# A change to a kernel

A Trainium2 kernel in raw Bass. Each change is traced through the code before it is run; then its result is given, and at the end why.

## The inputs

From the reference program:

~~~python
D_MODEL = 1024
BATCH = 1
SEQ = 256
DEPTH = 2
WINDOWS = (128, 512, 2048)
DILATIONS = (1, 4, 16)
N_GROUPS = 3
HEADS_PER_GROUP = 8
HEAD_DIM = 128
N_ATTN_HEADS = N_GROUPS * HEADS_PER_GROUP
ATTN_OUT_WIDTH = HEADS_PER_GROUP * HEAD_DIM
QKV_WIDTH = N_GROUPS * 3 * HEADS_PER_GROUP * HEAD_DIM
NUM_BUCKETS = 32
MAX_DISTANCE = 2048
LRU_WIDTH = D_MODEL
LRU_BLOCKS = 4
LRU_BLOCK_WIDTH = LRU_WIDTH // LRU_BLOCKS
LRU_CONV_WIDTH = 4
LRU_C = 8.0
D_FF = 3 * D_MODEL
FFN_CONV_WIDTH = 3
RMS_EPS = 1e-6
NEG_INF = -1e30
N_ATTN_LAYERS = (DEPTH + 1) // 2
N_LRU_LAYERS = DEPTH // 2
DEPTH_2 = 1
CTX_LEN = 256
GRID_W = 64
N_HEADS_GDN = 4
N_HEADS_RET = 4
W_GDN = N_HEADS_GDN * HEAD_DIM
W_RET = N_HEADS_RET * HEAD_DIM
MIX_WIDTH = W_GDN + W_RET
IN_COLS = 4 * W_GDN + 4 * N_HEADS_GDN + 4 * W_RET
CONV_K = 5
CHUNK = 64
D_FF_2 = ((8 * D_MODEL + 3 * 256 - 1) // (3 * 256)) * 256
ROPE_THETA = 10000.0
ROPE_SEQ_PAIRS = 16
ROPE_ROW_PAIRS = 24
ROPE_COL_PAIRS = 24
NORM_EPS = 1e-6
def setup_inputs(seed=0):
    out = dict(first_inputs(seed))
    for name, value in second_inputs(seed + 1).items():
        if name != "x":
            out[name + "_2"] = value
    return out
def setup_inputs(seed=0):
    import zlib
    import numpy as np
    out = dict(_drawn_inputs(seed))
    spreads = {}
    factors = {'lru_ga_b': 8.0,
     'lru_gx_b': 8.0,
     'ada_b_2': 3.05,
     'norm_mix_g_2': 3.425,
     'norm_ffn_g_2': 3.069,
     'gdn_a_log_2': 3.271,
     'gdn_norm_g_2': 8.0,
     'ret_norm_g_2': 6.952}
    for name, (base, spread) in spreads.items():
        noise = np.random.default_rng([zlib.crc32(name.encode()), seed]).standard_normal(out[name].shape)
        drawn = base * np.exp(spread * noise) if base else spread * noise
        out[name] = jnp.asarray(drawn.astype(out[name].dtype))
    for name, factor in factors.items():
        out[name] = (out[name] * factor).astype(out[name].dtype)
    return out
~~~

## The kernel

This version passes the check below. Parts that the changes do not touch are left out, as marked.

~~~python
from contextlib import ExitStack
import numpy as np
import concourse.bass as bass
from concourse import mybir
F32 = mybir.dt.float32
F32R = mybir.dt.float32r
ALU = mybir.AluOpType
ACT = mybir.ActivationFunctionType
AX = mybir.AxisListType
P = 128
D = 1024
KT = D // P
TT = 2
S = TT * P
# ... lines 15 to 19 left out
HEADS = 8
# ... lines 21 to 33 left out
BLK = 16
# ... lines 35 to 47 left out
C_LE, C_GE, C_GT, C_LT, C_ONE, C_ID = range(6)
C_LEVEL = 6
NCONST = 6 + 2 * LEVELS + 1
# ... lines 51 to 78 left out
def build_program(nc, A, out):
    ctx = ExitStack()
    with ctx:
# ... lines 82 to 84 left out
        def S_(name):
            if name not in sems:
                sems[name] = ctx.enter_context(nc.semaphore(name))
            return sems[name]
# ... lines 89 to 96 left out
        cst = sb("cst", [P, 6, P])
        modT = sb("modT", [P, 48, 2])
        small = sb("small", [P, 192])
        smallp = sb("smallp", [P, 64])
        tmpc = sb("tmpc", [P, 40])
        arena_space = nc.sbuf_tensor("arena", [P, ARENA], F32)
        arena = arena_space.__enter__()
        arena_space.__exit__(None, None, None)
        sb("below_parts", [P, PARTS_AT])
        parts = ctx.enter_context(nc.sbuf_tensor("parts", [P, NPARTS, 2, D + S], F32R))
        sb("below_hall", [P, 2048])
        hall = ctx.enter_context(nc.sbuf_tensor("hall", [P, 2, 2, KT, S], F32R))
        hparts = hall[:, 1]
        ps = ctx.enter_context(nc.psum_tensor("ps", [P, 8, 512], F32))
        table = nc.dram_tensor("distance_tables", [HEADS, GROUPS * WLEN], F32)
        matrices = nc.dram_tensor("matrices", [2, P, TT2, H4, P], F32)
        block_inverses = nc.dram_tensor("block_inverses", [NB, TT2 * H4, 2, BLK, BLK], F32)
        ident = cst[:, C_ID, :]
        def region(start, *shape):
            n = int(np.prod(shape))
            assert start + n <= ARENA, (start, shape)
            v = arena[:, start:start + n]
            if len(shape) == 1:
                return v
            names = "abcd"[:len(shape)]
            return v.rearrange(f"p ({' '.join(names)}) -> p {' '.join(names)}",
                               **{k: m for k, m in zip(names, shape)})
        def pcol(name, i=0, n=1):
            return par[:, PC[name] + i:PC[name] + i + n]
        xn = region(0, TT, D)
        hT = region(2048, KT, S)
        QKb = [region(3072 * b, GROUPS, 4, S) for b in range(2)]
        V = region(6144, TT, GROUPS, 4, P)
        L = [region(9216 + 1152 * b, GROUPS, 384) for b in range(2)]
        PT = region(11520, 9, P)
        bias = region(20992, HEADS, GROUPS, S)
        oT = region(31232, HEADS, S)
        onehot, wtab, negm = (region(9216 + 1152 * n, GROUPS, WLEN) for n in range(3))
        relb = region(12672, 24)
        aT = region(4096, FT, S)
        u = [region(10240 + 1024 * b, 4, S) for b in range(2)]
        gl = [region(12288 + 512 * b, 2, S) for b in range(2)]
        up_sum = [region(2048 + 1024 * b, 4, S) for b in range(2)]
        xc = region(4096, KT, S)
        gb = region(6144, KT, S)
        tr = region(8192, KT, S)
        ti = region(10240, KT, S)
        av = region(2048, KT, S)
        th = region(25088, KT, S)
        mu = region(0, KT, S)
        lT = region(8192, KT, S)
        lgw = region(20992, 2, 4, 2, S)
        def mm(o, l, r, start, stop):
            return nc.tensor.matmul(o, l, r, start=start, stop=stop)
        def landed(pe, chunk):
            i = POSITION[chunk]
            pe.wait_ge(S_(f"landed{i % NS}"), 16 * (i // NS + (i % NS > 0)))
            return ring[:, i % NS, :]
        def chunk_done(eng, chunk):
            eng.wait_ge(S_("chunk_used"), POSITION[chunk] + 1)
# ... lines 157 to 162 stand in the diff
                self.ready(act, t)
                nc.scalar.activation(xn[:, t, :], self.src[:, t, :], ACT.Square,
                                     accum_out=small[:, self.col + t:self.col + t + 1]).then_inc(S_("norm_squared"), 1)
# ... lines 166 to 173 stand in the diff
                for t in range(TT):
                    self.square(act, t)
            def vector_scale(self, dve):
                for t in range(TT):
                    self.scale(dve, t)
            def tensor(self, pe, rows=range(TT)):
                for t in rows:
# ... lines 181 to 187 stand in the diff
                for b in banks:
                    if which == 0:
                        eng.wait_ge(S_("norm_transposed"), KT // 2 * self.index + b + 1)
                        for k in (2 * b, 2 * b + 1):
                            last = nc.scalar.activation(self.into[:, 0, k, :], ps[:, self.banks[b], (k % 2) * S:(k % 2 + 1) * S], ACT.Identity,
                                                        scale=self.gain(k), bias=self.shift(k) if self.shift else 0.0)
                        last.then_inc(S_("norm_out_scalar"), 1)
                    else:
                        eng.wait_ge(S_("norm_out_scalar"), KT // 2 * self.index + b + 1)
                        for k in (2 * b, 2 * b + 1):
                            src = ps[:, self.banks[b], (k % 2) * S:(k % 2 + 1) * S]
                            if self.shift:
                                last = nc.vector.tensor_scalar(self.dst[:, k, :], src, self.gain(k), self.shift(k), ALU.mult, ALU.add)
                            else:
                                last = nc.vector.scalar_tensor_tensor(self.into[:, 1, k, :], src, self.gain(k), self.into[:, 0, k, :],
                                                                      ALU.mult, ALU.subtract)
                        if self.shift:
                            last.then_inc(S_("shifted"), 1)
                            eng.wait_ge(S_("shifted"), KT // 2 * self.shifted_before + b + 1)
                            last = nc.vector.tensor_tensor(self.into[:, 1, 2 * b:2 * b + 2, :], self.dst[:, 2 * b:2 * b + 2, :],
                                                           self.into[:, 0, 2 * b:2 * b + 2, :], ALU.subtract)
                        last.then_inc(S_("norm_out_vector"), 1)
            def bank_done(self, eng, b):
                eng.wait_ge(S_("norm_out_vector"), KT // 2 * self.index + b + 1)
            def done(self, eng):
                eng.wait_ge(S_("norm_out_scalar"), KT // 2 * (self.index + 1))
                eng.wait_ge(S_("norm_out_vector"), KT // 2 * (self.index + 1))
        def rstd(pool, name, index, col):
            for t in range(TT):
                pool.wait_ge(S_(name + "_squared"), TT * index + t + 1)
                c = slice(col + t, col + t + 1)
                nc.gpsimd.tensor_scalar(smallp[:, 32 + col + t:33 + col + t], small[:, c], 1.0 / D, EPS, ALU.mult, ALU.add).then_inc(S_("pool_step"), 1)
                pool_steps[0] += 1
                pool.wait_ge(S_("pool_step"), pool_steps[0])
                nc.gpsimd.tensor_tensor(smallp[:, c], smallp[:, 32 + col + t:33 + col + t], smallp[:, 31:32], ALU.pow).then_inc(S_(name + "_rstd"), 1)
        pool_steps = [0]
        UNITS = []
        units_split = {"high": 0, "low": 0}
        ahead = []
        def high_weights(act, n):
            chunk, weights, inputs, ready = UNITS[n]
            if POSITION[chunk] == 0:
                act.wait_ge(S_(f"first_chunk{n}"), 16)
            elif UNITS[n - 1][0] != chunk:
                landed(act, chunk)
            if n >= NPARTS:
                act.wait_ge(S_("parts_used"), n - NPARTS + 1)
            return nc.scalar.activation(unit_weights(n, 0, weights), weights, ACT.Copy)
        def low_weights(dve, n):
            weights = UNITS[n][1]
            return nc.vector.tensor_tensor(unit_weights(n, 1, weights), weights, unit_weights(n, 0, weights), ALU.subtract)
        def high_ahead(act, n):
            high_weights(act, n).then_inc(S_("high_ahead"), 1)
            ahead.append(n)
        def low_ahead(dve, n):
            dve.wait_ge(S_("high_ahead"), ahead.index(n) + 1)
            low_weights(dve, n)
        def high_parts(act, end):
            for n in range(units_split["high"], end):
# ... lines 247 to 249 left out
                if inputs is not None:
# ... lines 251 to 254 left out
        def low_parts(dve, end):
            for n in range(units_split["low"], end):
                _, weights, inputs, _ = UNITS[n]
# ... lines 258 to 260 left out
                if inputs is not None:
# ... lines 262 to 269 left out
        class SplitUp:
# ... lines 271 to 280 left out
            def bank(self, j):
                return 4 * ((j + self.last_low) % 2)
            def scalar(self, act, j):
                self.done(act, j)
                b = self.bank(j)
                nc.scalar.activation(up_sum[j % 2], ps[:, b:b + 4, S:2 * S], ACT.Copy).then_inc(S_("up_half"), 1)
            def vector(self, dve, j):
                dve.wait_ge(S_("up_half"), self.summed + j + 1)
                b = self.bank(j)
# ... lines 290 to 292 left out
            def tensor(self, pe, norm):
                for j in range(len(self.chunks)):
                    if j >= 2:
                        self.sum_ready(pe, j - 2)
                    for n in range(4):
                        u = self.first + 4 * j + n
                        b = self.bank(j) + n
                        pe.wait_ge(S_("low_parts"), u + 1)
                        for k in range(KT):
                            if j == 0 and n == 0 and k % 2 == 0:
                                norm.bank_done(pe, k // 2)
# ... lines 304 to 311 left out
        class SplitAttention:
# ... lines 313 to 327 left out
            def tensor(self, pe, i, banks, norm):
                for n in range(4):
# ... lines 330 to 332 left out
                    if i == 0:
                        norm.bank_done(pe, n)
# ... lines 335 to 355 left out
        class SplitLru:
# ... lines 357 to 366 left out
            def tensor(self, pe, i, norm=None):
                for n in range(4):
                    u = self.first + 4 * i + n
                    pe.wait_ge(S_("low_parts"), u + 1)
                    for k in range(KT):
                        if norm and n == 0 and k % 2 == 0:
                            norm.bank_done(pe, k // 2)
# ... lines 374 to 380 left out
        class SplitHeads:
# ... lines 382 to 388 left out
            def unit(self, pe, n, norm=None):
# ... lines 390 to 392 left out
                for k in range(KT):
                    if norm and k % 2 == 0:
                        norm.bank_done(pe, k // 2)
# ... lines 396 to 429 left out
        class SplitProjection:
            def __init__(self, number, chunks, src, tiles, ready):
                self.number, self.tiles = number, tiles
                self.first = len(UNITS)
                for kk in range(tiles):
                    c = chunks[kk // 4]
                    UNITS.append((c, slot(c)[:, kk % 4 * D:(kk % 4 + 1) * D], src[:, kk, :], lambda e, kk=kk: ready(e, kk)))
# ... lines 437 to 471 left out
        class Residual:
            def __init__(self, index, col, gain, product, normed=True, gain_ready=None):
                self.index, self.col, self.gain, self.normed, self.gain_ready = index, col, gain, normed, gain_ready
# ... lines 475 to 483 left out
            def gained(self, dve, t):
                if t == 0:
                    self.gain_ready(dve)
                if self.normed:
                    dve.wait_ge(S_("out_squared"), TT * self.index + t + 1)
# ... lines 489 to 493 left out
            def add(self, dve, t):
                if self.normed:
                    c = slice(self.col + t, self.col + t + 1)
                    dve.wait_ge(S_("out_rstd"), TT * self.index + t + 1)
                dve.wait_ge(S_("out_gained"), TT * self.index + t + 1)
                if self.normed:
                    last = nc.vector.scalar_tensor_tensor(x[:, t, :], xn[:, t, :], smallp[:, c], x[:, t, :], ALU.mult, ALU.add)
# ... lines 501 to 503 left out
            def pool(self, pool):
                rstd(pool, "out", self.index, self.col)
# ... lines 506 to 509 left out
            def x_ready(self, eng, t):
                eng.wait_ge(S_("out_x"), TT * self.index + t + 1)
# ... lines 512 to 527 left out
        LATENT = tuple(range(TT, 2 * TT))
# ... lines 529 to 585 left out
        rqT = region(15360, H4, S)
# ... lines 587 to 612 left out
        TRANS_BANK = {"kn": (0, 1, 2, 3), "knT": (0, 1, 2, 3), "v": (4, 5, 6, 7), "qn": (6, 7), "qnT": (4, 5),
                      "rkT": (2, 3, 4, 5), "rqT": (6, 7)}
        TRANS = [(what, t) for what in TRANS_BANK for t in (range(TT2) if len(TRANS_BANK[what]) == TT2 else LATENT)]
        ON_VECTOR = ("kn", "qn")
        def turned_bank(n):
            what, t = TRANS[n]
            banks = TRANS_BANK[what]
            return banks[t - (TT2 - len(banks))]
        def trans_done(eng, what, t):
            mine = what in ON_VECTOR
            n = TRANS.index((what, t))
            eng.wait_ge(S_("trans_v" if mine else "trans_a"), sum((w in ON_VECTOR) == mine for w, _ in TRANS[:n + 1]))
        def B4(b):
            return ps[:, b, :].rearrange("p (h d) -> p h d", h=H4)
        NORMED = [n for n, (what, t) in enumerate(TRANS) if what in ON_VECTOR]
        def length_at(n):
            what, t = TRANS[n]
# ... lines 630 to 652 left out
        def _(sp):
            sp.dma_start(x[:, :, :], A["x"].rearrange("(t p) d -> p t d", p=P)).then_inc(S_("x_in"), 16)
            sp.dma_start(cst[:, :, :], A["cst"][:, 0:6, :]).then_inc(S_("cst_in"), 16)
# ... lines 656 to 662 left out
            sp.dma_start(table.ap(), wtab[0:HEADS, :, :].rearrange("h g n -> h (g n)")).then_inc(S_("table_out"), 16)
            sp.dma_start(sel[:, :], A["sel"]).then_inc(S_("sel_in"), 16)
            sp.wait_ge(S_("table_out"), 16)
            for h in range(HEADS):
# ... lines 667 to 703 left out
        def _(pool):
            nc.gpsimd.memset(smallp[:, 31:32], -0.5).then_inc(S_("pool_step"), 1)
# ... lines 706 to 731 left out
            def inverse_length(i):
# ... lines 733 to 737 left out
                nc.gpsimd.tensor_tensor(r, r, smallp[:, 31:32].to_broadcast([P, H4]), ALU.pow).then_inc(S_("lengths_r"), 1)
            def by_head(a):
                return a.unsqueeze(2).to_broadcast([P, H4, P])
            def decay_in(d, t, kind):
                c = 8 * kind + 4 * d
                mask = cst[:, C_LT if d else C_GT, :].unsqueeze(1).to_broadcast([P, H4, P])
# ... lines 744 to 749 left out
            def heads_rstd(i, c, n):
                pool.wait_ge(S_("head_var"), i)
                nc.gpsimd.tensor_tensor(small[:, c:c + n], small[:, c:c + n], smallp[:, 31:32].to_broadcast([P, n]), ALU.pow).then_inc(S_("head_rstd"), 1)
# ... lines 753 to 769 left out
            trans_done(pool, "rqT", 3)
# ... lines 771 to 793 left out
        def _(act):
# ... lines 795 to 797 left out
            act.dma_start(negm[0:HEADS, :, :], A["negm"]).then_inc(S_("neg_in"), 16)
# ... lines 799 to 808 left out
            for kind, a, g in ORDER:
                if kind in "VK":
                    i = CHUNK[(kind, a, g)]
                    for n in range(2):
# ... lines 813 to 819 left out
                        src = ps[:, unit % 3, :]
# ... lines 821 to 824 left out
                        else:
# ... lines 826 to 828 left out
                            if n == 0:
                                dst = dst.rearrange("p (t q) -> p t q", q=P)[:, :, ::-1]
                                src = src.rearrange("p (t q) -> p t q", q=P)
                        nc_a.activation(dst, src, ACT.Copy).then_inc(S_("proj_out"), 1)
# ... lines 833 to 846 left out
                elif kind == "T":
                    if a:
                        act.wait_ge(S_("head_out"), a)
                    for n, m in ((0, 4), (1, 4), (2, 1)):
                        act.wait_ge(S_("pT"), 3 * a + n + 1)
                        src = ps[:, 6 + n % 2, 0:m * P].rearrange("p (a b) -> p a b", a=m)
                        nc_a.activation(PT[:, 4 * n:4 * n + m, :], src, ACT.Copy).then_inc(S_("pT_out"), 1)
# ... lines 854 to 904 left out
            def lru_gates(i):
                act.wait_ge(S_("lgate"), i + 1)
                for n in range(2):
                    ft = 2 * i + n
                    nc_a.activation(tr[:, ft, :], ps[:, 2 * (i % 2), n * S:(n + 1) * S], ACT.Tanh, scale=0.5, bias=small[:, 112 + ft:113 + ft])
                    nc_a.activation(ti[:, ft, :], ps[:, 2 * (i % 2) + 1, n * S:(n + 1) * S], ACT.Tanh, scale=0.5, bias=small[:, 120 + ft:121 + ft]).then_inc(S_("lru_tanh"), 1)
                for n in range(2):
                    ft = 2 * i + n
                    act.wait_ge(S_("lru_tanh"), ft + 1)
# ... lines 914 to 975 left out
            def conv_taps(i):
                n = CONV[i]
                heads, src = conv_source(i)
# ... lines 979 to 982 left out
                nc_a.activation(cu[i % 2][:, 0:w], src, ACT.Identity, scale=hw2[:, 2 * 12 + n:2 * 12 + n + 1]).then_inc(S_("qkv_tap"), 1)
# ... lines 984 to 987 left out
            def lengths(n):
                act.wait_ge(S_("trans"), n + 1)
                for h in range(H4):
                    c = length_at(n) + h
                    last = nc_a.activation(squared[NORMED.index(n)][:, h, :], ps[:, turned_bank(n), h * P:(h + 1) * P], ACT.Square, accum_out=rsq[:, c:c + 1])
                last.then_inc(S_("lengths"), 1)
            def turned(what, t):
                n = TRANS.index((what, t))
                act.wait_ge(S_("trans"), n + 1)
                dst = {"rqT": rqT, "rkT": rkT, "knT": kT, "qnT": qT, "v": vT}[what]
                tt = t - TT if what in ("rqT", "qnT") else t
                sc = HD_SCALE if what in ("rqT", "qnT") else 1.0
                nc_a.activation(dst[:, :, tt * P:(tt + 1) * P], B4(turned_bank(n)), ACT.Copy, scale=sc).then_inc(S_("trans_a"), 1)
# ... lines 1001 to 1075 left out
            act.dma_start(lvl[:, :, :], A["cst"][:, 6:, :]).then_inc(S_("lvl_in"), 16)
            for t in range(TT2):
                turned("rkT", t)
            for t in LATENT:
                turned("rqT", t)
# ... lines 1081 to 1154 left out
        def _(dve):
# ... lines 1156 to 1164 left out
            v.tensor_tensor(wtab[0:HEADS, :, :], ps[0:HEADS, 0:3, 0:WLEN], negm[0:HEADS, :, :], ALU.add).then_inc(S_("table"), 1)
# ... lines 1166 to 1180 left out
            for kind, h, g in ORDER:
# ... lines 1182 to 1191 left out
                elif kind == "S":
                    Lh = L[h % 2]
                    if h == 0:
                        dve.wait_ge(S_("bias_in"), 16 * HEADS)
# ... lines 1196 to 1204 left out
                    if h == HEADS - 1:
# ... lines 1206 to 1210 left out
            def gated_ffn(layer, up):
                for j in range(12):
# ... lines 1213 to 1215 left out
                    for tap, sh in ((1, 1), (0, 2)):
                        for n in range(4):
                            ft = 2 * j + n % 2 + FT * (n // 2)
                            src = up_sum[j % 2][:, n, 0:S - sh]
                            dst = u[j % 2][:, n, sh:S]
                            last = v.scalar_tensor_tensor(dst, src, pcol("ffn_conv_w", (layer * 3 + tap) * 48 + ft), dst, ALU.mult, ALU.add)
# ... lines 1222 to 1275 left out
            def lru_conv(i):
                dve.wait_ge(S_("lru_tap"), 2 * i + 2)
                for sh in (1, 2, 3):
                    for n in range(2):
                        ft = 2 * i + n
                        dst = xc[:, ft, sh:S]
                        src = ps[:, 4 + i, n * S:(n + 1) * S - sh]
                        last = v.scalar_tensor_tensor(dst, src, pcol("lru_conv_w", (3 - sh) * 8 + ft), dst, ALU.mult, ALU.add)
# ... lines 1284 to 1358 left out
            def conv(i):
                n = CONV[i]
                heads, src = conv_source(i)
                segs = 2 if heads.both else 1
                dve.wait_ge(S_("qkv_tap"), i + 1)
                src3 = src.rearrange("p (a b) -> p a b", a=segs)
# ... lines 1365 to 1395 left out
            def normalized(what, t):
                n = TRANS.index((what, t))
                c = length_at(n)
                dve.wait_ge(S_("lengths_r"), NORMED.index(n) + 1)
                dst = kn[:, t, :, :] if what == "kn" else qT[:, :, (t - TT) * P:(t - TT + 1) * P]
                v.tensor_tensor(dst, B4(turned_bank(n)), rsq[:, c:c + 4].unsqueeze(2).to_broadcast([P, H4, P]), ALU.mult).then_inc(S_("trans_v"), 1)
# ... lines 1402 to 1492 left out
            for d in DIRS:
                diagonal = inverses[:, d, :, :].rearrange("p i j -> p (i j)")[:, 0:BLK * BLK:BLK + 1]
                last = v.memset(diagonal, 1.0)
# ... lines 1496 to 1543 left out
            for d in DIRS:
                dve.wait_ge(S_("decay"), 2 * TT2 + d + 1)
                link(v.tensor_tensor(rET[d], rET[d], bh(cst[:, C_GE if d else C_LE, :]), ALU.mult))
# ... lines 1547 to 1593 left out
            for step in range(STEPS):
# ... lines 1595 to 1598 left out
                for l in range(LEVELS):
# ... lines 1600 to 1614 left out
                    if l == 1 and step >= 2:
                        for d in DIRS:
                            dve.wait_ge(S_("decay"), 2 * TT2 + 2 + later(step, d))
                            v.tensor_tensor(ET[d], ET[d], bh(cst[:, C_GE if d else C_LE, :]), ALU.mult).then_inc(S_("ET"), 1)
# ... lines 1619 to 1623 left out
                            last = v.tensor_tensor(xx, xx, half_bank(4 * d + 2, l, d == 1), ALU.subtract)
                        last.then_inc(S_("X_out"), 1)
                if step < 3:
                    for d in DIRS:
                        expand(step + 1, d)
                if step >= 2:
                    for d in DIRS:
                        dve.wait_ge(S_("ET"), later(step, d))
                        dve.wait_ge(S_("qk"), later(step, d))
                        v.tensor_tensor(ET[d], B4(4 * d + 2), ET[d], ALU.mult).then_inc(S_("Pm"), 1)
                if step < 3:
                    for d in DIRS:
                        dve.wait_ge(S_("dS"), nth(step, d))
                        update_state(St[d], 0, step, d, 4 * d + 3, S_("state"))
                if step == STEPS - 1:
                    low_parts(dve, p_mix2.first + 2)
                if step >= 2:
                    for d in DIRS:
                        dve.wait_ge(S_("o"), later(step, d))
                        output_part(0, step, d, 4 * d, 4 * d + 2)
            low_parts(dve, p_mix2.first + 3)
            for i, t in enumerate((1, 0)):
                dve.wait_ge(S_("head_sq"), 8 + 4 * (i + 1))
                c = 144 + 4 * t
                v.tensor_scalar(small[:, c + 16:c + 20], small[:, c:c + 4], 1.0 / P, EPS, ALU.mult, ALU.add).then_inc(S_("head_var"), 1)
            ada_out(ADA_MIDDLE)
            low_parts(dve, p_mix2.first + 4)
            for i, t in enumerate((1, 0)):
                dve.wait_ge(S_("head_rstd"), i + 2)
                for h in range(H4):
                    last = v.scalar_tensor_tensor(y2[0][:, t, h, :], y2[0][:, t, h, :], small[:, 160 + 4 * t + h:161 + 4 * t + h],
                                                  zt[:, t, h * P:(h + 1) * P], ALU.mult, ALU.mult)
                last.then_inc(S_("mixed"), 1)
            modulation(16, "ffn_g2", 32, 0)
            for ahead_unit in (4, 5):
                low_ahead(dve, p_mix2.first + ahead_unit)
            p_mix2.vector(dve)
            r_mix2.vector(dve)
            n_ffn2.scale(dve, 0)
            ada_out(10)
            n_ffn2.scale(dve, 1)
            low_parts(dve, up_ffn2.first + 1)
            ada_out(11)
            dve.wait_ge(S_("modc"), 3)
            n_ffn2.evacuate(dve, 1)
            low_parts(dve, up_ffn2.first + NPARTS)
            low_parts(dve, up_ffn2.upto(0))
            for j in range(11):
                up_ffn2.vector(dve, j)
                low_parts(dve, up_ffn2.upto(j) + 1)
                dve.wait_ge(S_("tanh2"), j + 1)
                link(v.scalar_tensor_tensor(gl[j % 2], gl[j % 2], 1.0, up_sum[j % 2][:, 0:2, :], ALU.add, ALU.mult))
                v.scalar_tensor_tensor(aT[:, 2 * j:2 * j + 2, :], gl[j % 2], 0.5, up_sum[j % 2][:, 2:4, :], ALU.mult, ALU.mult).then_inc(S_("aT2"), 1)
                low_parts(dve, up_ffn2.upto(j + 1))
            p_ffn2.vector(dve)
            r_ffn2.vector(dve)
            dve.wait_ge(S_("gain"), 16 * 5)
            for t in range(TT):
                dve.wait_ge(S_("last_rstd"), t + 1)
# ... lines 1683 to 1691 stand in the diff
            last.then_inc(S_("tables"), 1)
            pe.wait_ge(S_("cst_in"), 16)
            n_mix0.tensor(pe)
            def ada(i):
                w = landed(pe, ("ada", i, 0)).rearrange("p (k n) -> p k n", k=KT)
                pe.wait_ge(S_("cond"), 1)
                if i >= 2:
                    pe.wait_ge(S_("ada_row_out"), i - 1)
                for k in range(KT):
                    c = 32 * (k % 4)
                    last = nc.tensor.matmul(ps[c:c + 32, ada_bank(i), :], condT[:, k, :], w[:, k, :],
                                            start=k < 4, stop=k >= 4)
                last.then_inc(S_("chunk_used"), 1)
            def ada_turn(i):
                pe.wait_ge(S_("ada_row_out"), i + 1)
                if i:
                    pe.wait_ge(S_("ada_out"), i)
                o = turn_bank(i)
                if i // 2 in (2, 5):
                    last = mm(ps[:, o, :], sel[:, 0:P], row[:, i % 2, :], True, True)
                else:
                    for m in range(4):
                        last = mm(ps[:, o, 2 * m:2 * m + 2], row[:, i % 2, m * P:(m + 1) * P], sel[:, P:P + 2], True, True)
                last.then_inc(S_("ada_t"), 1)
            pe.wait_ge(S_("table"), 1)
            for kind, a, g in ORDER:
                if kind in "VK":
                    unit = UNIT[(kind, a, g)]
                    if unit >= 2:
                        pe.wait_ge(S_("proj_out"), unit - 1)
                    qkv0.tensor(pe, CHUNK[(kind, a, g)], (unit % 3, (unit + 1) % 3), n_mix0)
                elif kind == "A":
                    if a == 0:
                        pe.wait_ge(S_("proj_out"), 2 * len(proj))
                        pe.wait_ge(S_("sel_in"), 16)
                    ada(a)
                    if a:
                        ada_turn(a - 1)
                elif kind == "W":
                    if a == 0:
                        pe.wait_ge(S_("ada_out"), ADA_EARLY)
                        pe.wait_ge(S_("logits"), HEADS)
                    p_mix0.unit(pe, a)
                elif kind == "H":
                    ada_turn(ADA_EARLY - 1)
                elif kind == "S":
                    pe.wait_ge(S_("proj_out"), UNIT[("K", a // 2, 2)] + 2)
                    if a:
                        pe.wait_ge(S_("logits"), a)
                    q = QKb[(a // 2) % 2]
                    for gg in range(GROUPS):
                        mm(ps[:, 3 + gg, 0:256], q[:, gg, a % 2, P:2 * P], q[:, gg, 2 + a % 2, :], True, True)
# ... lines 1744 to 1752 stand in the diff
                        n = i // 4
                        if i == 0 and a:
                            pe.wait_ge(S_("pT_out"), 3 * a)
                        if i == 4 and a:
                            pe.wait_ge(S_("oT"), a)
                        if i == 8:
                            pe.wait_ge(S_("pT_out"), 3 * a + 1)
                        last = nc.tensor.transpose(ps[:, 6 + n % 2, (i % 4) * P:(i % 4 + 1) * P], L[a % 2][:, gg, c:c + P], ident)
                        if i % 4 == 3 or i == 8:
                            last.then_inc(S_("pT"), 1)
                else:
                    pe.wait_ge(S_("pT_out"), 3 * a + 3)
                    pe.wait_ge(S_("proj_out"), UNIT[("V", a // 4, 2)] + 2)
                    h4 = a % 4
                    for gg in range(GROUPS):
                        mm(ps[:, 7, 0:P], V[:, 0, gg, h4, :], PT[:, 2 * gg, :], gg == 0, gg == GROUPS - 1)
                    for gg in range(GROUPS):
                        mm(ps[:, 7, P:S], V[:, 0, gg, h4, :], PT[:, 2 * gg + 1, :], gg == 0, False)
                    for gg in range(GROUPS):
                        last = mm(ps[:, 7, P:S], V[:, 1, gg, h4, :], PT[:, 6 + gg, :], False, gg == GROUPS - 1)
                    last.then_inc(S_("head_out"), 1)
# ... lines 1774 to 1793 stand in the diff
            up_ffn0.tensor(pe, n_ffn0)
            p_ffn0.tensor(pe)
            beside_norm(3, 5, r_ffn0, n_mix1)
            def lru_gate(i, w):
                pe.wait_ge(S_("lru_xc"), i + 1)
                if i >= 2:
                    pe.wait_ge(S_("lru_tanh"), 2 * (i - 1))
                for which in range(2):
                    for n in range(2):
                        for k in range(2):
                            last = mm(ps[:, 2 * (i % 2) + which, n * S:(n + 1) * S], w[:, which, i, k, n * P:(n + 1) * P], xc[:, 2 * i + k, :],
                                      k == 0, k == 1)
                last.then_inc(S_("lgate"), 1)
            lin1.tensor(pe, 0, n_mix1)
            lin1.tensor(pe, 1)
            pe.wait_ge(S_("gate_w_in"), 16)
            lru_gate(0, lgw)
            lru_gate(1, lgw)
            pe.wait_ge(S_("lru_xc"), 2)
            lin1.tensor(pe, 2)
            lru_gate(2, lgw)
# ... lines 1815 to 1822 stand in the diff
            for kk in range(12):
                p_ffn1.unit(pe, kk)
            up_ffn1.sum_ready(pe, 11)
            n_ctx.tensor(pe)
            p_ffn1.tensor(pe, 12)
            beside_norm(7, 9, r_ffn1, n_lat)
            def turn(what, t):
                n = TRANS.index((what, t))
                src = {"v": vT, "kn": kT, "qn": qT}.get(what)
                if what in ("rqT", "rkT"):
                    s_ = rq[:, t - TT, :, :] if what == "rqT" else rk[:, t, :, :]
                elif what == "knT":
                    s_ = kn[:, t, :, :]
                elif what == "qnT":
                    s_ = qT[:, :, (t - TT) * P:(t - TT + 1) * P]
                else:
                    c0 = (t - TT if what == "qn" else t) * P
                    s_ = src[:, :, c0:c0 + P]
                b = turned_bank(n)
                for h in range(H4):
                    last = nc.tensor.transpose(ps[:, b, h * P:(h + 1) * P], s_[:, h, :], ident)
                last.then_inc(S_("trans"), 1)
            def heads(bank, left_of, right_of, start=True, stop=True):
                for h in range(H4):
                    last = mm(ps[:, bank, h * P:(h + 1) * P], left_of[:, h, :], right_of[:, h, :], start, stop)
                return last
            def tile(a, t):
                return a[:, :, t * P:(t + 1) * P]
            def lemask(d):
                return cst[:, C_GE if d else C_LE, :]
            def decay_transposed(d, bank):
                for h in range(H4):
                    last = mm(ps[:, bank, h * P:(h + 1) * P], gS[d][:, h, :], lemask(d), True, True)
                last.then_inc(S_("diff"), 1)
            def difference(n):
                d = n % 2
                pe.wait_ge(S_("gS"), n + 1)
                if n >= 2:
                    pe.wait_ge(S_("decay"), n - 1)
                else:
                    pe.wait_ge(S_("qkv_conv"), 5 + n)
                mm(ps[:, 4 + n % 2, :], lemask(d), gS[d].rearrange("p a b -> p (a b)"), True, True).then_inc(S_("diff"), 1)
            def key_products(t):
                if t >= 2:
                    pe.wait_ge(S_("A"), 2 * (t - 1))
                else:
                    pe.wait_ge(S_("qkv_conv"), 7 + t)
                heads(6 + t % 2, tile(kT, t), tile(kT, t)).then_inc(S_("kk"), 1)
            n_ctx.done(pe)
            for m in range(H4):
                w_k.unit(pe, m, n_lat if m == 0 else None)
            pe.wait_ge(S_("wab"), 2)
            pe.wait_ge(S_("qkv_conv"), 1)
            for k in range(KT):
                for w_part, x_part in ((0, 1), (0, 0), (1, 0)):
                    last = nc.tensor.matmul(ps[0:16, AB_BANK, :].rearrange("p (a b) -> p a b", a=2), wab_parts[:, w_part, k, :], hall[:, :, x_part, k, :],
                                            start=k == 0 and x_part == 1, stop=k == KT - 1 and w_part == 1)
            last.then_inc(S_("ab"), 1)
            w_rv.unit(pe, 0)
            pe.wait_ge(S_("ab_row"), 1)
            for t in range(TT2):
                last = mm(AB[:, t, :], ab_row[:, t * P:(t + 1) * P], cst[0:16, C_ID, 0:16], True, True)
# ... lines 1885 to 1892 left out
            for m in range(H4):
                pe.wait_ge(S_("tok_scalar"), m + 1)
                if m == 3:
                    pe.wait_ge(S_("EX"), 1)
                w_v.unit(pe, m)
                if m == 1:
                    for t in range(TT2):
                        trans_done(pe, "kn", t)
                        turn("knT", t)
                    pe.wait_ge(S_("tok_scalar"), TT2)
                    pe.wait_ge(S_("dec"), 1)
                    for i in range(5):
                        last = mm(ps[:, SUMS_BANK, 64 * i:64 * i + 64], cst[:, i, :], dec[:, :, :].rearrange("p a b -> p (a b)"), True, True)
                    last.then_inc(S_("sums"), 1)
            trans_done(pe, "knT", 3)
            def differences(t):
                difference(2 * t)
                difference(2 * t + 1)
            w_rk.unit(pe, 0, lambda: differences(0))
            key_products(0)
            w_rk.unit(pe, 1, lambda: differences(1))
            key_products(1)
            w_rk.unit(pe, 2, lambda: differences(2))
            key_products(2)
            differences(3)
            w_rk.unit(pe, 3, lambda: key_products(3))
            pe.wait_ge(S_("qkv_silu"), 8)
            pe.wait_ge(S_("decay"), 2 * TT2)
            for t in range(TT2):
                if t == 2:
                    pe.wait_ge(S_("A"), 2 * TT2)
                turn("v", t)
            for m in range(H4):
                trans_done(pe, "v", m)
                w_q.unit(pe, m)
            pe.wait_ge(S_("tok_vector"), 2)
            for n in range(4):
                w_z.unit(pe, n)
            pe.wait_ge(S_("qkv_silu"), 12)
            for t in LATENT:
                turn("qn", t)
            pe.wait_ge(S_("tok_vector"), 4)
            for n in range(4):
                w_rq.unit(pe, n)
            for t in LATENT:
                trans_done(pe, "qn", t)
                turn("qnT", t)
            for d in DIRS:
                pe.wait_ge(S_("gS"), 2 * TT2 + d + 1)
                decay_transposed(d, 6 + d)
            pe.wait_ge(S_("tok_vector"), TT2 + TT)
            for n in range(4):
                w_rg.unit(pe, n)
            pe.wait_ge(S_("tok_vector"), TT2 + 2 * TT)
            for t in range(TT2):
                if t == 2:
                    trans_done(pe, "qnT", 3)
                turn("rkT", t)
            pe.wait_ge(S_("decay"), 2 * TT2 + TT)
# ... lines 1952 to 1958 stand in the diff
                    for d in DIRS:
                        t = TILE_OF[d][step]
                        if step > 2:
                            pe.wait_ge(S_("rPm"), later(step - 1, d))
                        heads(4 * d, tile(rkT, t), tile(rqT, t - TT)).then_inc(S_("rqk"), 1)
                    for d in DIRS:
                        t = TILE_OF[d][step]
                        pe.wait_ge(S_("rstate"), nth(step - 1, d))
                        if step > 2:
                            pe.wait_ge(S_("o_out"), later(step - 1, d))
                        heads(4 * d + 1, tile(rqT, t - TT), rSt[d])
                if step < 3:
                    for d in DIRS:
                        pe.wait_ge(S_("rkdec"), nth(step, d))
                        if step:
                            pe.wait_ge(S_("rstate"), nth(step - 1, d))
                        heads(4 * d + 3, rkdec[d], rv[:, TILE_OF[d][step], :, :]).then_inc(S_("rdS"), 1)
                if step >= 2:
                    for d in DIRS:
                        pe.wait_ge(S_("rPm"), later(step, d))
                        heads(4 * d + 2, rPm[d], rv[:, TILE_OF[d][step], :, :]).then_inc(S_("ro"), 1)
            def y_transposes(i):
                kind, h = int(i < 2), 2 * (i % 2)
                for n in range(2):
                    for t in range(TT):
                        last = nc.tensor.transpose(ps[:, Y_BANK[i], n * S + t * P:n * S + (t + 1) * P], y2[kind][:, t, h + n, :], ident)
                last.then_inc(S_("yT"), 1)
            for step in range(STEPS):
                if step > 2:
                    pe.wait_ge(S_("o_out"), 4 + (step - 2) * 2)
                if step:
                    pe.wait_ge(S_("vnew_out"), 2 * step)
                for d in DIRS:
                    pe.wait_ge(S_("X_in"), nth(step, d))
                    for h in range(H4):
                        last = nc.tensor.transpose(ps[:, 4 * d, h * P:(h + 1) * P], X[d][:, h, :], ident)
                    last.then_inc(S_("X_turned"), 1)
                if step >= 2:
                    for d in DIRS:
                        pe.wait_ge(S_("gS"), 2 * TT2 + 2 + later(step, d))
                        pe.wait_ge(S_("state"), nth(step - 1, d))
                        decay_transposed(d, 4 * d + 3)
                for l in range(LEVELS):
                    for d in DIRS:
                        t = TILE_OF[d][step]
                        if l:
                            pe.wait_ge(S_("X_out"), level(step, l - 1, d))
                        else:
                            pe.wait_ge(S_("XT_in"), nth(step, d))
                            pe.wait_ge(S_("o_out"), 4)
                        heads(4 * d, Am[4 * d + t], XT[d]).then_inc(S_("Y"), 1)
                    if l == LEVELS - 1 and step >= 2:
                        for d in DIRS:
                            t = TILE_OF[d][step]
                            heads(4 * d + 2, tile(kT, t), tile(qT, t - TT)).then_inc(S_("qk"), 1)
                    for d in DIRS:
                        pe.wait_ge(S_("Y_out"), level(step, l, d))
                        last = heads(4 * d + 1, X[d], Ys[l][d])
                        if l < LEVELS - 1:
# ... lines 2018 to 2029 left out
                for d in DIRS:
# ... lines 2031 to 2034 left out
                    else:
                        pe.wait_ge(S_("wT_out"), nth(step - 1, d))
                        pe.wait_ge(S_("state"), nth(step - 1, d))
                        for h in range(H4):
                            mm(ps[:, 4 * d + 1, h * P:(h + 1) * P], XT[d][:, h, :], Rv[d][:, h, :], True, False)
                            last = mm(ps[:, 4 * d + 1, h * P:(h + 1) * P], wT[d][:, h, :], St[d][:, h, :], False, True)
# ... lines 2041 to 2078 left out
def weight_stream(i):
# ... lines 2080 to 2083 left out
    for c, (kind, a, b) in enumerate(STREAM):
        if kind == "V":
            at = ((b * 3 + 2) * HEADS + 4 * a) * P
            w = qkv[:, at:at + 512]
        elif kind == "K":
            q, k = ((b * 3 + s) * HEADS * P + 2 * a * P for s in range(2))
# ... lines 2090 to 2113 left out
def constants():
    r = np.arange(P)
    l, m = r[:, None], r[None, :]
    cst = np.zeros((P, NCONST, P), np.float32)
    for n, mask in enumerate((l <= m, l >= m, l > m, l < m, l >= 0 * m, l == m)):
        cst[:, n, :] = mask
    for n in range(LEVELS):
        w = BLK << n
        same = l // (2 * w) == m // (2 * w)
        cst[:, 6 + n, :] = same & (l // w % 2 == 0) & (m // w % 2 == 1)
        cst[:, 6 + LEVELS + n, :] = same & (l // w % 2 == 1) & (m // w % 2 == 0)
    cst[:, 6 + 2 * LEVELS, :] = l // BLK == m // BLK
# ... lines 2126 to 2131 left out
    negm = np.full((HEADS, GROUPS, WLEN), NEG, np.float32)
# ... lines 2133 to 2153 left out
    return {"cst": cst, "onehot": onehot, "negm": negm, "rope": rope, "sel": sel}
# ... lines 2155 to 2184 left out
~~~

## The check

Each version is built for the chip and then run in the instruction-level simulator with its race detector on. The run must end, and the outputs must be finite and agree with the reference within bounds. A version can fail by a data race, a semaphore race, a deadlock, NaN or inf, wrong values, a read of memory that it has not written, or a refusal by the build. The simulator fills memory that was never written with NaN and refuses most reads of bytes that still belong to an earlier tile. The race detector takes semaphore waits and drains, with what follows from them, as order. Queue order serves between TensorE's matmuls and transposes, except in the row-tile case below; on another engine it does not order a compute instruction's write after an earlier compute instruction's read, whatever the distance. It also counts as data races, when nothing orders them, two engines on one PSUM bank and 32-partition quadrant, reads included; two matmuls from different row tiles of one tiling mode into one bank and quadrant; and two Pool instructions in which different Q7 cores both read or both write the same 16 partitions, the cores being counted from each operand's start partition. A wait on an engine's compute instruction covers its earlier compute instructions. Most reads of SBUF or PSUM bytes last written under another tensor's name are refused, padding included.

## Change 1, to the kernel above

~~~diff
--- before.py
+++ after.py
@@ -157,6 +157,7 @@
         class Norm:
             def __init__(self, index, col, src, scaled, dst, gain, shift, ready, banks=(4, 5, 6, 7), into=hparts, shifted_before=0):
                 self.into, self.shifted_before = into, shifted_before
+                self.diagonal = src is not scaled
                 self.index, self.col, self.src, self.scaled, self.dst = index, col, src, scaled, dst
                 self.gain, self.shift, self.ready, self.banks = gain, shift, ready, banks
             def square(self, act, t):
@@ -166,8 +167,13 @@
             def scale(self, dve, t):
                 c = slice(self.col + t, self.col + t + 1)
                 dve.wait_ge(S_("norm_rstd"), TT * self.index + t + 1)
-                nc.vector.tensor_scalar(self.scaled[:, t, :], self.src[:, t, :],
-                                        smallp[:, c], None, ALU.mult).then_inc(S_("norm_scaled"), 1)
+                if self.diagonal:
+                    if self.index == 0:
+                        dve.wait_ge(S_("cst_in"), 16)
+                    nc.vector.tensor_scalar(self.scaled[:, t, 0:P], ident, smallp[:, c], None, ALU.mult).then_inc(S_("norm_scaled"), 1)
+                else:
+                    nc.vector.tensor_scalar(self.scaled[:, t, :], self.src[:, t, :],
+                                            smallp[:, c], None, ALU.mult).then_inc(S_("norm_scaled"), 1)
             def pool(self, pool):
                 rstd(pool, "norm", self.index, self.col)
             def scalar_square(self, act):
@@ -181,7 +187,10 @@
                     pe.wait_ge(S_("norm_scaled"), TT * self.index + t + 1)
                     for k in range(KT):
                         o = ps[:, self.banks[k // 2], (k % 2) * S + t * P:(k % 2) * S + (t + 1) * P]
-                        last = nc.tensor.transpose(o, self.scaled[:, t, k * P:(k + 1) * P], ident)
+                        if self.diagonal:
+                            last = mm(o, self.src[:, t, k * P:(k + 1) * P], self.scaled[:, t, 0:P], True, True)
+                        else:
+                            last = nc.tensor.transpose(o, self.scaled[:, t, k * P:(k + 1) * P], ident)
                         if t == TT - 1 and k % 2:
                             last.then_inc(S_("norm_transposed"), 1)
             def evacuate(self, eng, which, banks=range(KT // 2)):
@@ -1683,9 +1692,6 @@
                 v.scalar_tensor_tensor(xn[:, t, :], x[:, t, :], smallp[:, 26 + t:27 + t], gains[:, 0, :], ALU.mult, ALU.mult).then_inc(S_("final"), 1)
         @block.tensor
         def _(pe):
-            def constant_products(bank, times):
-                for _ in range(times):
-                    mm(ps[:, bank, 0:2 * P], ident, cst[:, 0:2, :].rearrange("p a b -> p (a b)"), True, True)
             pe.wait_ge(S_("rel_in"), 32)
             for g in range(GROUPS):
                 last = mm(ps[0:HEADS, g, 0:WLEN], relb[0:BUCKETS, HEADS * g:HEADS * (g + 1)], onehot[0:BUCKETS, g, :], True, True)
@@ -1744,9 +1750,6 @@
                         last = mm(ps[:, 3 + gg, 256:384], q[:, gg, a % 2, 0:P], q[:, gg, 2 + a % 2, 0:P], True, True)
                     last.then_inc(S_("scores"), 1)
                 elif kind == "T":
-                    if a == HEADS - 1:
-                        pe.wait_ge(S_("pT_out"), 3 * a)
-                        constant_products(6, 17)
                     pe.wait_ge(S_("probs"), a + 1)
                     blocks = [(gg, c) for gg in range(GROUPS) for c in (256, 0)] + [(gg, 128) for gg in range(GROUPS)]
                     for i, (gg, c) in enumerate(blocks):
@@ -1774,20 +1777,16 @@
             def beside_norm(first, end, residual, norm):
                 pe.wait_ge(S_("out_gained"), TT * residual.index + 1)
                 ada(first)
-                constant_products((first + 1) % 2, 3)
                 pe.wait_ge(S_("out_gained"), TT * residual.index + 2)
                 for i in range(first + 1, end):
                     ada(i)
                     ada_turn(i - 1)
                 if end - first == 1:
                     ada_turn(first)
-                    constant_products(3, 3)
                 norm.tensor(pe, [0])
-                constant_products(3, 4)
                 if end - first > 1:
                     ada_turn(end - 1)
                 norm.tensor(pe, [1])
-                constant_products(3, 10 if norm.shift else 5)
                 pe.wait_ge(S_("ada_out"), end)
             p_mix0.tensor(pe, 3)
             beside_norm(2, 3, r_mix0, n_ffn0)
@@ -1815,8 +1814,6 @@
             lru_gate(3, lgw)
             pe.wait_ge(S_("lru_xc"), 4)
             lin1.tensor(pe, 3)
-            pe.wait_ge(S_("lru_tanh"), 6)
-            constant_products(0, 16)
             p_mix1.tensor(pe)
             beside_norm(5, 7, r_mix1, n_ffn1)
             up_ffn1.tensor(pe, n_ffn1)
@@ -1952,7 +1949,6 @@
             for t in LATENT:
                 turn("rqT", t)
             trans_done(pe, "rqT", 3)
-            constant_products(turned_bank(TRANS.index(("rqT", 3))), 22)
             pe.wait_ge(S_("tok_vector"), TT2 + 3 * TT)
             for step in range(STEPS):
                 if step >= 2:
~~~

### Trace

1. Hunks in the diff's order.
 - `Norm.__init__`: adds the flag `self.diagonal = src is not scaled`.
 - `Norm.scale`: with the flag, VectorE writes 128 columns of `scaled[:, t, 0:P]` from `ident` times `smallp[:, c]`; index 0 also waits `cst_in` at 16.
 - `Norm.tensor`: with the flag, the transpose becomes `mm(o, src block, scaled[:, t, 0:P], True, True)` into the same PSUM slice.
 - `constant_products` and all its calls go: PSUM banks 6, 0/1, 3, 0 and the `rqT` bank. Two waits go too: `pT_out` at `3 * a` (a = 7) and `lru_tanh` at 6.

2. The arithmetic. `mm` computes `l.T @ r`. With l = `x[:, t, kP:(k+1)P]`, laid out [token, feature], and r = diag(rstd), laid out [token, token], output (f, q) is x[q, f]·rstd[q]. The old path scaled row q and transposed it, giving the same element. For t = 0, k = 0 the target is bank `banks[0]`, columns 0:128. For t = 1, k = 1 it is `banks[0]`, columns 384:512. For t = 1, k = 7 it is `banks[3]`, columns 384:512. These are the old addresses, 128 fp32 columns each, inside one bank. `ident` is `l == m`, so off-diagonal products are zero times finite x. Values agree to fp32 rounding.

3. Do the new start flags harm anything? Eight k times two t give 16 products, each with start and stop. By the Trainium skill's PSUM page, a first matmul clears written bits, not data, over its bank and overwrites its own columns. Four blocks share a bank and none accumulates later, so clearing a neighbour's bits loses nothing. The suspicion closes on `True, True`.

4. Legality. The VectorE op has one SBUF tensor input, `ident` [128,128], a [128,1] pointer scalar and an SBUF output; all start at partition 0. The matmul has a stationary [128,128] and a moving [128,128], both in SBUF, with output in PSUM, so the engine can read and write all three. The printed constants and arena are F32. The declaration of `x` is left out, but it was already read as the norm's source.

5. Who writes `ident` before VectorE reads it? The sync queue issues `sp.dma_start(cst[:, :, :], ...)` with `then_inc(S_("cst_in"), 16)`, near the start with no wait printed ahead of it. At index 0 VectorE waits for the full 16. Later norms follow that wait on the same engine. Within index 0, t = 1 repeats a met wait. Could the new wait block a cycle? The DMA depends on nothing from VectorE in the printed lines, so it completes regardless.

6. Does the diagonal write race with `square`? ScalarE writes `xn[:, t, :]` as its discarded square output and increments `norm_squared`. Pool's `rstd` waits for that at `TT * index + t + 1`, then increments `norm_rstd`, which VectorE awaits before writing columns 0:128. For index 0 the thresholds are 1 and 2. Write after write is therefore ordered. Columns 128:1024 of `xn` now keep squares, but the new matmul reads only 0:128. `Residual.add` reads `xn[:, t, :]` only after `out_gained`, where the residual has prepared its own content.

7. The moved read: TensorE now reads `src`, chiefly `x`, where earlier it read `scaled`. Is x complete? TensorE waits `norm_scaled`; that follows VectorE's `norm_rstd` wait, Pool's `norm_squared` wait, and ScalarE's `self.ready(act, t)` before it reads `self.src`. The chain carries the x write, from DMA or `out_x`, to TensorE.

8. Can x be overwritten while TensorE reads it? The printed writer is `Residual.add`, `x[:, t, :]` on VectorE, for the following product. That product is issued on TensorE after the norm's matmuls, and its completion leads through `out_gained` to the add. A wait on a later TensorE instruction covers the earlier reads. For the middle norms, for example `n_ffn0`, the order is norm, `up_ffn0`, `p_ffn0`, then `r_ffn0`; the x write comes after. The last, `n_ffn2`, has the same shape with `r_ffn2`.

9. What about an in-place norm? When `src` and `scaled` are one object the flag is false and both old branches run unchanged, so a context block is not replaced by a diagonal. The constructor calls, `n_ctx` among them, are left out, so which norms take each branch cannot be confirmed; no printed line shows two aliases of one block.

10. The `pT_out` wait removed at a = 7 was `3 * a` = 21. In the same "T" branch the loop keeps `if i == 0 and a: pe.wait_ge(S_("pT_out"), 3 * a)`, also 21, before the first transpose into bank 6. The next write group waits `oT` and the last waits 22. Nothing is uncovered.

11. The `lru_tanh` wait at 6 protected bank 0 from the removed products, because `lru_gate(2)` uses banks 0 and 1. Might `p_mix1.tensor` have leaned on it? Its body and banks are left out. If it writes banks 0 to 3, the old 6 never covered gate 3's reads of banks 2 and 3 (values 7 and 8), so the projection must carry an order of its own that reaches the later tanh reads. ScalarE's tanh instructions are in one program order, and any such order at 8 covers 6. The dependence is plausible rather than printed in full.

12. The other deleted products increment nothing and wait for nothing. In `beside_norm` the surviving calls keep `out_gained`, `ada_row_out`, `ada_out` and `norm_scaled` waits. `trans_done(pe, "rqT", 3)` stays. No increment count moves: `norm_scaled` still rises TT = 2 per norm, and `norm_transposed` rises at k = 1, 3, 5, 7 of t = 1, four per norm. Fewer writes to banks 0, 1, 3, 6 and 7 only remove conflicts.

13. Weighing. The riskiest new access is TensorE's read of `x`, closed by `pe.wait_ge(S_("norm_scaled"), TT * self.index + t + 1)` before it and by the `out_gained` chain after it. The residual doubts are the hidden constructors and `p_mix1`'s hidden waits. No printed line produces a fault, so the forecast is a pass.

Verdict before the run: it passes the check (chance of passing: 87 in 100).

### Result

The version passed the check. It also gave the right result on a Trainium2 chip.

## Why change 1 passed

A near version failed with a data race:

~~~text
RaceCondition: Single-core race (core 0)
READ(cst) without proper synchronization with prior op WRITE(cst) that updates cst_in to 16, but this READ only waited on cst_in >= 0. The prior op is SDMA packets on HWDGE queue of SP (qSPDynamicHW) engines 0,1,2,3,4,5,6,7,8,9,10,11,12,13,14,15 (#1 on engine 0).
Prior Instruction I-53 :  SP DMACopy out=[dt.float32@cst_set:[[768, 128], [1, 768]]] in=[dt.float32@in_cst_set:[[1664, 128], [1, 768]]] queue=qSPDynamicHW mode=Copy oob_is_err=True cce_op=AluOpType.bypass single_packet=False ant_dge_precooked=True  update:S[cst_in]+=16
[cut]
~~~

From that version to this one:

~~~diff
--- before.py
+++ after.py
@@ -169,4 +169,6 @@
                 dve.wait_ge(S_("norm_rstd"), TT * self.index + t + 1)
                 if self.diagonal:
+                    if self.index == 0:
+                        dve.wait_ge(S_("cst_in"), 16)
                     nc.vector.tensor_scalar(self.scaled[:, t, 0:P], ident, smallp[:, c], None, ALU.mult).then_inc(S_("norm_scaled"), 1)
                 else:
~~~

The easiest place to break is the new operand of `scale`. Where `self.diagonal` is set, VectorE multiplies `ident`, which is `cst[:, C_ID, :]`, instead of `self.src`. Those bytes come from `sp.dma_start(cst[:, :, :], A["cst"][:, 0:6, :]).then_inc(S_("cst_in"), 16)`. The older order, `norm_rstd` behind Pool and ScalarE, carries the arrival of the norm's source and says nothing of `cst`. TensorE's own `pe.wait_ge(S_("cst_in"), 16)` does not by itself order this first VectorE product.

The line that keeps it right is `dve.wait_ge(S_("cst_in"), 16)` under `self.index == 0`. It comes before the first diagonal product on VectorE. Later norms follow that wait on the same engine, so they inherit the order.

The near version lacks exactly these two lines. Its message names a `READ(cst)` that "only waited on cst_in >= 0" against SP's DMA I-53, which brings `cst_in` to 16. The reader's entry is cut; it is likely this VectorE product. In the old `scale`, `ident` was not an operand, so no wait was needed there.

The deciding rule stands in the message, and the Trainium skill's DMA page agrees: only the full 16 means that all data has landed. The simulator and the chip run both passed for the version with the wait.

The trace in hindsight. Step 5 decided it: it asked who writes `ident` before VectorE reads it and closed on the full wait of 16, the very lines that the near version lacks. Step 13 ranked the read of `x` as riskier, though the near failure lay in `ident`. Recounted: `3 * a` = 21 and the last wait 22 at a = 7; `lru_tanh` reaches 5 and 6 for gate 2, 7 and 8 for gate 3; four blocks share each norm bank. Step 9 rested on left-out constructors and step 11 on the left-out body of `p_mix1`; step 8 used left-out parts of the residual. The pass shows that none of these brought a failure in the simulator.

To carry over. When an engine's instruction takes a constant loaded by DMA as a new operand, check that this engine waits, itself or through a chain of waits that carries it, for that load's full completion count before its first such read; a wait on another engine, or one that covers only a different input, as the `norm_rstd` wait does here, does not by itself order it.
